# A change to a kernel

A Trainium2 kernel in raw Bass. Each change is traced through the code before it is run; then its result is given, and at the end why.

## The inputs

From the reference program:

~~~python
D_MODEL = 1024
BATCH = 1
SEQ = 512
DEPTH = 2
DEC_BATCH = 8
DEC_SEQ = 8
PAST_LEN = 2048
PAGE_SIZE = 128
N_MIXERS = 2
N_ATTN_LAYERS = (DEPTH + N_MIXERS - 1) // N_MIXERS
N_REC_LAYERS = DEPTH // N_MIXERS
N_HEADS = 16
QK_NOPE = 64
QK_ROPE = 32
V_HEAD = 64
Q_LORA = 512
KV_LORA = 256
ROPE_THETA = 10000.0
SOFTMAX_SCALE = (QK_NOPE + QK_ROPE) ** -0.5
Q_BLOCK = 128
LRU_WIDTH = D_MODEL
N_LRU_BLOCKS = 8
LRU_BLOCK = LRU_WIDTH // N_LRU_BLOCKS
LRU_C = 8.0
REC_CONV_W = 4
D_FF = 3 * D_MODEL
FFN_CONV_W = 3
EPS = 1e-6
kernel_name = "hybrid_mla_rglru_convffn_step"
~~~

The reference program's inputs, by name, type and shape:

~~~text
x_prompt: float32 [1, 512, 1024]
x_sample: float32 [8, 8, 1024]
cache_ckv: float32 [1, 160, 128, 256]
cache_krope: float32 [1, 160, 128, 32]
page_table: int32 [8, 16]
state_lru_h: float32 [1, 8, 1024]
state_lru_conv: float32 [1, 8, 3, 1024]
state_ffn_conv: float32 [2, 8, 2, 3072]
norm_mix: float32 [2, 1024]
norm_ffn: float32 [2, 1024]
attn_w_down: float32 [1, 1024, 800]
attn_g_q_lora: float32 [1, 512]
attn_w_uq: float32 [1, 512, 1536]
attn_g_kv_lora: float32 [1, 256]
attn_g_qn: float32 [1, 64]
attn_g_qr: float32 [1, 32]
attn_g_kn: float32 [1, 64]
attn_g_kr: float32 [1, 32]
attn_w_uk: float32 [1, 256, 16, 64]
attn_w_uv: float32 [1, 256, 16, 64]
attn_w_o: float32 [1, 1024, 1024]
rec_w_in: float32 [1, 1024, 2048]
rec_conv_w: float32 [1, 4, 1024]
rec_conv_b: float32 [1, 1024]
rec_w_a: float32 [1, 8, 128, 128]
rec_b_a: float32 [1, 8, 128]
rec_w_i: float32 [1, 8, 128, 128]
rec_b_i: float32 [1, 8, 128]
rec_lambda: float32 [1, 1024]
rec_w_out: float32 [1, 1024, 1024]
ffn_w_up: float32 [2, 1024, 6144]
ffn_conv_w: float32 [2, 3, 3072]
ffn_conv_b: float32 [2, 3072]
ffn_w_down: float32 [2, 3072, 1024]
~~~

## The kernel

This version passes the check below. Parts that the changes do not touch are left out, as marked.

~~~python
from contextlib import ExitStack
import concourse.bass as bass
from concourse import mybir
F32 = mybir.dt.float32
F32R = mybir.dt.float32r
I32 = mybir.dt.int32
BF16 = mybir.dt.bfloat16
ALU = mybir.AluOpType
ACT = mybir.ActivationFunctionType
AX = mybir.AxisListType
P = 128
D = 1024
DC = D // P
TP, NB, TS = 512, 8, 8
TN = NB * TS
T = TP + TN
HT = T // 2
NH, DN, DR, DV = 16, 64, 32, 64
QL, KL = 512, 256
HQ = NH * TS
PAGES, PAGE = 16, 128
SEQ_BLOCKS = PAGES + 1
# ... lines 23 to 50 left out
A_UK, A_CKV, A_OT, A_V, A_QC, A_P = 0, 5120, 8576, 13184, XN, AP_
# ... lines 52 to 56 left out
def build(nc, I, O):
    with ExitStack() as ctx:
        def sb(name, shape, dt=F32):
            return ctx.enter_context(nc.sbuf_tensor(name, shape, dt))
        def sem(name):
            return ctx.enter_context(nc.semaphore(name))
# ... lines 63 to 73 left out
        snew = sb("snew", [P, NB, HQ])
# ... lines 75 to 79 left out
        ps = ctx.enter_context(nc.psum_tensor("ps", [P, 8, 512], F32))
        def area(off, *dims, dt=F32):
            n = 1
            for d in dims:
                n *= d
            if dt is F32:
                v = arena[:, off:off + n]
            else:
                v = nc.alloc_sbuf_tensor_at(f"split_{off}_{n}", [P, n], dt, offset=arena_at + 4 * off)[:]
            if len(dims) == 2:
                return v.rearrange("p (a b) -> p a b", a=dims[0])
            if len(dims) == 3:
                return v.rearrange("p (a b c) -> p a b c", a=dims[0], b=dims[1])
            if len(dims) == 4:
                return v.rearrange("p (a b c d) -> p a b c d", a=dims[0], b=dims[1], c=dims[2])
            return v
# ... lines 96 to 121 left out
        def load_tile(sp, t, src, it=0):
# ... lines 123 to 127 left out
        def split_hi(act, t, it=0):
# ... lines 129 to 131 left out
            act.copy(whi[:, t % RING, :], raw[:, t % RING, :]).then_inc(w_hi, 1)
        def split_lo(pool, t, it=0):
# ... lines 134 to 136 left out
        def product(pe, out, wh, wl, xh, xl, first, last):
            for o, a, b in zip(out, xh, xl):
                pe.matmul(o, wh, a, start=first, stop=False)
# ... lines 140 to 147 left out
        def tile_product(pe, t, a, xh, xl, it=0, at=0, kn=8, ready=None, part=None):
# ... lines 149 to 159 left out
        def ones_product(pe, bank, m, src, first=True, last=True, n=P):
            for i in range(2):
                mm = pe.matmul(ps[0:n, bank + i, 0:HT], m, src[:, i * HT:(i + 1) * HT], start=first, stop=last)
# ... lines 163 to 210 left out
        def add_x(dve, t, d, it=0):
# ... lines 212 to 214 left out
        def x_added(eng, t, it=0):
            eng.wait_ge(acc_free[t % 2], (t + AOFF) // 2 + 1 + 2 * it)
        s_id, s_cst, s_nat, s_small = sem("s_id"), sem("s_cst"), sem("s_nat"), sem("s_small")
        s_x = [sem(f"s_x{i}") for i in range(5)]
# ... lines 219 to 226 left out
        def load_x(sp, i):
            if i < 4:
                sp.dma_start(xin[:, i, :], I["x_prompt"][0, i * P:(i + 1) * P, :]).then_inc(s_x[i], 16)
            else:
                sp.dma_start(xin[0:TN, 4, :], I["x_sample"].rearrange("b t d -> (b t) d")).then_inc(s_x[4], 16)
# ... lines 232 to 256 left out
        def transpose_inputs(pe):
# ... lines 258 to 263 left out
            for i in range(XTOK):
                n = P if i < 4 else TN
                pe.wait_ge(s_x[i], 16)
# ... lines 267 to 281 left out
        def input_squares(act):
            for i in range(XTOK):
                n = P if i < 4 else TN
                act.wait_ge(s_x[i], 16)
# ... lines 286 to 372 left out
        def down_high(act, c):
            act.wait_ge(d_f, c + 1)
            act.copy(cq_hi[:, c, :] if c < 4 else ckv_hi[:, c - 4, :], down_dst(c)).then_inc(d_hi, 1)
# ... lines 376 to 443 left out
        def rows_kept(act, a, g):
            act.wait_ge(on_ps, g + 1)
            b = 2 * (a % 2)
            act.copy(onat[:, 2 * g:2 * g + 2, :], ps[:, b:b + 2, 0:KL + DR]).then_inc(acc_free[a % 2], 1)
# ... lines 448 to 456 left out
        qc = area(A_QC, NH, T)
# ... lines 458 to 467 left out
        def load_uq(sp, t):
            sp.wait_ge(w_used, t - RING + 1)
            w = I["attn_w_uq"][0].rearrange("(k p) (h e) -> p k h e", p=P, e=DN + DR)
            for j in range(2):
                c = UQ_CHUNK[UQ_TILE.index(t) + j]
                for k in range(4):
                    dst = raw[:, t % 4, (4 * j + k) * P:(4 * j + k + 1) * P]
# ... lines 475 to 478 left out
                    sp.dma_start(dst.rearrange("p (h e) -> p h e", e=e), src).then_inc(w_loaded[t % 4], 16)
# ... lines 480 to 485 left out
        def uk_high(act, k):
            t = UK0 + k
            act.wait_ge(w_loaded[t % RING], loaded(t))
            act.copy(uk[:, 0, k, 0:768], raw[:, t % RING, 0:768])
            act.copy(uk[:, 0, k, 896:1152], raw[:, t % RING, 768:1024]).then_inc(w_hi, 1)
# ... lines 491 to 504 left out
        def uk_turned(act, k, a):
# ... lines 506 to 509 left out
            act.copy(wukT[:, :, k * P:(k + 1) * P], ps[:, b:b + 2, :].rearrange("p a (j n) -> p (a j) n", n=P))\
# ... lines 511 to 638 left out
        qs = area(A_P + 2048, NH, TN)
# ... lines 640 to 642 left out
        vals = area(A_V, 4, D)
# ... lines 644 to 699 left out
        def value_kept(eng, copy, i, s):
            eng.wait_ge(v_ps, i + 1)
            copy(vals[:, i // 2, (i % 2) * 512:(i % 2 + 1) * 512], ps[:, V_BANK[i], :]).then_inc(s, 1)
        def head_turn(v, j):
            k, odd = j // 2, j % 2
            return v[:, k, :, :].rearrange("p b (h o t) -> p b h o t", o=2, t=TS)[:, :, :, odd, :]
        def values_dve(dve):
# ... lines 707 to 709 left out
            dve.tensor_copy(snew[DN:DN + DR, :, :].rearrange("p b (h t) -> p b h t", h=NH),
# ... lines 711 to 735 left out
        def values_act(act):
# ... lines 737 to 739 left out
            value_kept(act, act.copy, 0, v_act)
            value_kept(act, act.copy, 1, v_act)
            uq_done(act, 11)
            key_root(act, 0)
            value_kept(act, act.copy, 4, v_act)
            value_kept(act, act.copy, 5, v_act)
            for j in range(4):
                act.wait_ge(qa_ps, j + 1)
                for b in range(NB):
                    ins = act.copy(head_turn(qabs[0], j)[:, b],
# ... lines 750 to 761 left out
        UNITS = 4 * NH
# ... lines 763 to 829 left out
        def prompt_pe(pe):
# ... lines 831 to 849 left out
            attend(pe, NH - 1)
        def prompt_act(act):
            for u in range(UNITS + LAG):
# ... lines 853 to 864 left out
                if u >= LAG:
# ... lines 866 to 868 left out
                    if qb == 0 and h >= 2:
                        act.wait_ge(p_o, h - 1)
                    act.copy(pT[:, h % 2, 0:qb + 1, qb * P:(qb + 1) * P],
                             ps[:, 2 + v % 2, 0:(qb + 1) * P].rearrange("p (k q) -> p k q", q=P)).then_inc(p_tev, 1)
        def prompt_dve(dve):
            for u in range(UNITS + 1):
                if u < UNITS:
                    h, qb = divmod(u, 4)
                    n = (qb + 1) * P
                    dve.wait_ge(p_s, u + 1)
                    if u >= 4:
                        dve.wait_ge(p_exp, u - 3)
                    dve.tensor_reduce(cols[:, u % 4:u % 4 + 1], ps[:, u % 2, 0:n], AX.X, ALU.max, negate=True)\
                       .then_inc(p_max, 1)
                if u >= 1:
                    v = u - 1
                    m = (v % 4 + 1) * P
                    dve.wait_ge(p_exp, v + 1)
                    dve.reciprocal(cols[:, 8 + v % 4:9 + v % 4], cols[:, 4 + v % 4:5 + v % 4]).then_inc(p_inv, 1)
                    dve.wait_ge(p_inv, v + 1)
                    dve.tensor_scalar(pr[v % 4][:, 0:m], pr[v % 4][:, 0:m], cols[:, 8 + v % 4:9 + v % 4], None,
                                      ALU.mult).then_inc(p_ok, 1)
                if u < UNITS:
                    if u % 8 == 1 and h // 2 < 7:
                        key_evacuate(dve, h // 2 + 1)
                    if u % 8 == 6 and h // 2 < 7:
                        key_norm(dve, h // 2 + 1)
                    if u % 8 == 7 and u >= 15:
                        outputs(dve, u // 8 - 1)
                    if u in (32, UNITS - 1):
                        new_block(dve, 0 if u == 32 else 1)
                    if u == 32:
                        dve.memset(cpg[:, 0:PAGES, KL:KL + 1], 1.0).then_inc(s_init, 1)
            outputs(dve, 7)
        def outputs(dve, j):
            dve.wait_ge(p_o, 2 * j + 2)
            if j == 0:
                dve.wait_ge(s_onat, 64)
            dve.tensor_copy(oT[:, j, 0:TP], ps[:, 6, :]).then_inc(p_oev, 1)
        def new_block(dve, g):
            dve.wait_ge(p_n, 8 * g + 8)
            for b in range(NB):
                ins = dve.tensor_tensor(snew[0:TN, b, g * 64:(g + 1) * 64].rearrange("p (h t) -> p h t", h=8),
                                        ps[0:TN, 7, :].rearrange("p (h b t) -> p b h t", h=8, b=NB)[:, b],
                                        nmask[:, b * TS:(b + 1) * TS].unsqueeze(1).to_broadcast([TN, 8, TS]), ALU.add)
            ins.then_inc(p_nev, 1)
        cpg = area(A_QC, 2 * PAGES, 260)
        s_all = [area(A_P + i * SEQ_BLOCKS * HQ, SEQ_BLOCKS, HQ) for i in range(2)]
        a_sb = [area(A_P + 2 * SEQ_BLOCKS * HQ + i * 512, 4, HQ) for i in range(2)]
        sqk = area(A_P + 2 * SEQ_BLOCKS * HQ + 1024, 2, 1024)
        ctxT = area(A_CKV, 2, NH, TN)
        ct_hi = area(A_CKV + 2048, 5, P, dt=F32R)
        ct_lo = area(A_CKV + 2048 + 5 * P, 5, P, dt=F32R)
        krp = sb("krp", [P, 8, DR])
        krT = sb("krT", [3 * DR, 2, P], F32R)
        qr_s = sb("qr_s", [3 * DR, 2, HQ], F32R)
        ssq = sb("ssq", [P, 2, 4 * NH])
        cx = area(A_V, KL)
# ... lines 927 to 938 stand in the diff
        g_ln, g_rs, g_s1, g_s = sem("g_ln"), sem("g_rs"), sem("g_s1"), sem("g_s")
        q_hi, q_lo = sem("q_hi"), sem("q_lo")
        x_max, x_mt, x_m, x_dg, x_mb, x_sub, x_exp, x_ctx, x_inv, x_cx, x_ct, x_cev = (
            sem("x_max"), sem("x_mt"), sem("x_m"), sem("x_dg"), sem("x_mb"), sem("x_sub"), sem("x_exp"),
            sem("x_ctx"), sem("x_inv"), sem("x_cx"), sem("x_ct"), sem("x_cev"))
        s_init = sem("s_init")
        def first(b):
            return isinstance(b, int) and b == 0
        def page_load(sp, b, par, i, free):
            page = sp.value_load(pt[0:1, bass.ds(b * PAGES + i, 1)], min_val=0, max_val=I["cache_ckv"].shape[1] - 1)
            src = I["cache_ckv"][0][bass.ds(page, 1), :, :].rearrange("a p c -> p (a c)")
            if free and i in (0, 2):
                sp.wait_ge(t_ps, b * PAGES + i // 2 - 3)
            elif (free and i >= 4) or i >= 8 or (par and not free):
                sp.wait_ge(t_ps, b * PAGES + i - 6)
            sp.dma_start(cpg[:, par * PAGES + i, 0:KL], src).then_inc(pg_in[i % 8], 16)
            src = I["cache_krope"][0][bass.ds(page, 1), :, :].rearrange("a p c -> p (a c)")
            sp.dma_start(krp[:, i % 8, :], src).then_inc(pg_in[i % 8], 16)
        def turn(pe, b, par, i):
            for j in range(1 if i % 4 else 4):
                pe.wait_ge(pg_in[(i + j) % 8], 32 * (b * 2 + i // 8 + 1))
            if i >= 2 or not first(b):
                pe.wait_ge(t_lo, b * PAGES + i - 1)
            bank = 3 + i % 2
            for k in range(2):
                mm = pe.transpose(ps[:, bank, k * P:(k + 1) * P], cpg[:, par * PAGES + i, k * P:(k + 1) * P], ident)
            if i % 4 == 0:
                mm = pe.transpose(ps[:, bank, 2 * P:3 * P],
                                  krp[:, i % 8:i % 8 + 4, :].rearrange("p a b -> p (a b)"), ident)
            mm.then_inc(t_ps, 1)
        def ct(v, i):
            at = 3 * (i % 2)
            return v[:, at:at + (3 if i % 4 == 0 else 2), :]
        def ct_all(v, i):
            return ct(v, i).rearrange("p a b -> p (a b)")
        def rope_rows(v, i):
            return f32(v[DR * (i % 4):DR * (i % 4 + 1), 2, :])
        def page_products(pe, b, par, i):
            pe.wait_ge(t_lo, b * PAGES + i + 1)
            later = i >= 1 or not first(b)
            if i == 0:
                pe.wait_ge(q_hi, b + 1)
                pe.wait_ge(q_lo, b + 1)
            c0 = [0, 384, 768 if par else 896]
            for j in range(3):
                if later:
                    pe.wait_ge(kb_sq, 3 * (b * PAGES + i) - 2 + j)
                    if j == 2:
                        pe.wait_ge(a_ev, b * PAGES + i)
                col = slice(c0[j], c0[j] + 384)
                for k in range(2):
                    pe.matmul(ps[:, j, 0:384], ct(ct_hi, i)[:, k, :], uk[:, 0, k, col], start=(k == 0), stop=False)
                    pe.matmul(ps[:, j, 0:384], ct(ct_hi, i)[:, k, :], uk[:, 1, k, col], start=False, stop=False)
                    mm = pe.matmul(ps[:, j, 0:384], ct(ct_lo, i)[:, k, :], uk[:, 0, k, col], start=False,
                                   stop=(k == 1))
                mm.then_inc(kb_mm, 1)
# ... lines 995 to 1002 stand in the diff
            if i == 3:
                pe.wait_ge(x_max, b + 1)
                pe.wait_ge(x_cev, b + 1)
                pe.transpose(ps[:, 7, 0:P], mx, ident).then_inc(x_mt, 1)
            if i == 5:
                pe.wait_ge(x_dg, b + 1)
# ... lines 1009 to 1015 stand in the diff
                    rhs = cpg[:, par * PAGES + k, 0:KL + 1] if k < PAGES else cnat[:, :]
                    mm = pe.matmul(ps[:, 7, 0:KL + 1], s_all[par][0:n, k, :], rhs, start=(k == 0),
                                   stop=(k == SEQ_BLOCKS - 1))
                if i == 13:
                    mm.then_inc(x_ctx, 1)
            if i == 15:
                pe.wait_ge(x_cx, b + 1)
                for k in range(2):
                    mm = pe.transpose(ps[:, 7, k * P:(k + 1) * P], cx[:, k * P:(k + 1) * P], ident)
                mm.then_inc(x_ct, 1)
        def seq_pe(pe, b, par, tail, last):
            for i in range(PAGES):
                if i < PAGES - 1:
                    turn(pe, b, par, i + 1)
                elif not last:
                    turn(pe, b + 1, 1 - par, 0)
                page_products(pe, b, par, i)
                if tail:
                    tail_pe(pe, b - 1, 1 - par, i)
        def hi_act(act, b, par, i):
            act.wait_ge(t_ps, b * PAGES + i + 1)
            if i >= 2 or not first(b):
# ... lines 1038 to 1051 stand in the diff
            act.activation(v, v, ACT.Ln, bias=EPS, scale=1.0 / DN).then_inc(g_ln, 1)
            act.wait_ge(g_ln, b * 4 + g + 1)
            act.activation(v, v, ACT.Exp, scale=-0.5).then_inc(g_rs, 1)
        def query_act(act, b, par, first):
            if not first:
                act.wait_ge(b_mm, PAGES * (b - 1))
            rope = snew[DN:DN + DR, bass.ds(b, 1), :].rearrange("p a q -> p (a q)")
            act.copy(qr_s[0:DR, par, :], rope)
            act.copy(qr_s[2 * DR:3 * DR, par, :], rope)
            c0 = 768 if par else 1152
            act.copy(uk[:, 0, :, c0:c0 + P], f32(qabs[0][:, :, bass.ds(b, 1), :]).rearrange("p k a q -> p k (a q)"))\
               .then_inc(q_hi, 1)
        def query_dve(dve, b, par, first):
            if not first:
                dve.wait_ge(kb_mm, 3 * PAGES * (b - 1))
                dve.wait_ge(b_mm, PAGES * (b - 1))
                dve.wait_ge(x_ctx, b - 1)
            c0 = 768 if par else 1152
            dve.tensor_copy(uk[:, 1, :, c0:c0 + P], f32(qabs[1][:, :, bass.ds(b, 1), :]).rearrange("p k a q -> p k (a q)"))
            dve.wait_ge(q_hi, b + 1)
            dve.tensor_tensor(qr_s[DR:2 * DR, par, :], snew[DN:DN + DR, bass.ds(b, 1), :].rearrange("p a q -> p (a q)"),
                              f32(qr_s[2 * DR:3 * DR, par, :]), ALU.subtract)
            dve.tensor_copy(s_all[par][0:TN, PAGES, :], snew[0:TN, bass.ds(b, 1), :].rearrange("p a q -> p (a q)"))\
# ... lines 1075 to 1080 stand in the diff
                    hi_act(act, b, par, i + 1)
                elif not last:
                    hi_act(act, b + 1, 1 - par, 0)
                for j in range(3):
                    act.wait_ge(kb_mm, 3 * (b * PAGES + i) + j + 1)
                    if j == 0 and (i >= 2 or not first(b)):
                        act.wait_ge(sq_ok, b * PAGES + i - 1)
                    if j < 2:
                        dst, src = sqk[:, i % 2, j * 384:(j + 1) * 384], ps[:, j, 0:384]
# ... lines 1090 to 1099 stand in the diff
            act.activation(v, v, ACT.Exp).then_inc(x_exp, 1)
        def lo_dve(dve, b, par, i):
            dve.wait_ge(t_hi, b * PAGES + i + 1)
            if i >= 2 or not first(b):
# ... lines 1104 to 1121 stand in the diff
            dve.tensor_tensor(flat, flat, ps[:, 5 + g % 2, :], ALU.add).then_inc(g_s, 1)
            dve.wait_ge(g_s, n + 1)
            if g == 0:
                if not (isinstance(b, int) and b == 0):
                    dve.wait_ge(x_max, b)
                dve.tensor_tensor(run, flat[:, 0:2 * P], flat[:, 2 * P:4 * P], ALU.max).then_inc(x_run, 1)
            else:
                for k in range(2):
                    dve.wait_ge(x_run, b * 8 + 2 * g - 1 + k)
                    dve.tensor_tensor(run, run, flat[:, 2 * k * P:2 * (k + 1) * P], ALU.max).then_inc(x_run, 1)
        def tail_dve(dve, b, par, i):
            if i == 2:
                dve.wait_ge(x_run, 8 * b + 7)
                dve.tensor_tensor(mx, run[:, 0:P], run[:, P:2 * P], ALU.max).then_inc(x_run, 1)
                dve.wait_ge(x_run, 8 * b + 8)
                dve.wait_ge(q_lo, b + 1)
                dve.tensor_tensor(mx, mx, s_all[par][:, PAGES, :], ALU.max).then_inc(x_max, 1)
            if i == 4:
                dve.wait_ge(x_mt, b + 1)
                dve.tensor_reduce(cols[:, 12:13], ps[:, 7, 0:P], AX.X, ALU.max).then_inc(x_m, 1)
                dve.wait_ge(x_m, b + 1)
# ... lines 1143 to 1151 stand in the diff
                dve.reciprocal(cols[:, 13:14], ps[:, 7, KL:KL + 1]).then_inc(x_inv, 1)
                dve.wait_ge(x_inv, b + 1)
                dve.tensor_scalar(cx, ps[:, 7, 0:KL], cols[:, 13:14], None, ALU.mult).then_inc(x_cx, 1)
            if i == 15:
                dve.wait_ge(x_ct, b + 1)
                for k in range(2):
                    ins = dve.tensor_copy(ctxT[:, k, :, bass.ds(b * TS, TS)],
                                          ps[:, 7, k * P:(k + 1) * P].rearrange("p (h t) -> p h t", t=TS))
                ins.then_inc(x_cev, 1)
        def seq_dve(dve, b, par, tail, last):
            for i in range(PAGES):
                if i < PAGES - 1:
                    lo_dve(dve, b, par, i + 1)
# ... lines 1165 to 1173 stand in the diff
                if i % 4 == 1 and (i > 1 or not first(b)):
                    if i == 1:
                        group_dve(dve, b - 1, 1 - par, 3)
                    else:
                        group_dve(dve, b, par, i // 4 - 1)
                if tail:
                    tail_dve(dve, b - 1, 1 - par, i)
                if i == 14 and not last:
                    query_dve(dve, b + 1, 1 - par, isinstance(b, int) and b == 0)
        LAST = NB - 1
        def sample_pe(pe):
            turn(pe, 0, 0, 0)
            pe.wait_ge(p_oev, 8)
            pe.wait_ge(p_nev, 2)
            pe.wait_ge(s_init, 2)
            seq_pe(pe, 0, 0, False, False)
            for r in range(3):
                seq_pe(pe, r * 2 + 1, 1, True, False)
                seq_pe(pe, r * 2 + 2, 0, True, False)
            seq_pe(pe, LAST, 1, True, True)
            for i in range(PAGES):
                tail_pe(pe, LAST, 1, i)
            pe.wait_ge(s_uv, 16)
            pe.wait_ge(x_cev, NB + 1)
            for h in range(NH):
                r = slice(DV * (h % 2), DV * (h % 2) + DV)
                for k in range(2):
                    mm = pe.matmul(ps[r, 0, (h // 2) * TN:(h // 2 + 1) * TN], uv2[:, k, h * DV:(h + 1) * DV],
                                   ctxT[:, k, h, :], start=(k == 0), stop=(k == 1))
            mm.then_inc(o_mm, 1)
        uv2 = area(A_UK, 2, D)
        o_hi, o_lo = h_hi, h_lo
        o_mm, o_ev = sem("o_mm"), sem("o_ev")
        def sample_act(act):
            hi_act(act, 0, 0, 0)
            act.wait_ge(qa_lo, 4)
            query_act(act, 0, 0, True)
            seq_act(act, 0, 0, False, False)
            with act.Fori(0, 3) as r:
                seq_act(act, r * 2 + 1, 1, True, False)
# ... lines 1214 to 1219 stand in the diff
                split_hi(act, WO0 + d)
            act.wait_ge(x_cev, NB + 1)
            for c in range(DC):
                if c == 0:
                    act.wait_ge(o_ev, 1)
                act.copy(o_hi[:, c, :], oT[:, c, :]).then_inc(d_hi, 1)
        def sample_dve(dve):
            dve.wait_ge(p_tev, UNITS)
            dve.wait_ge(p_o, NH)
            lo_dve(dve, 0, 0, 0)
            dve.memset(s_all[0][TN:P, PAGES, :], NEG).then_inc(x_cev, 1)
            dve.memset(s_all[1][TN:P, PAGES, :], NEG)
            dve.memset(cpg[:, PAGES:2 * PAGES, KL:KL + 1], 1.0).then_inc(s_init, 1)
            query_dve(dve, 0, 0, True)
            seq_dve(dve, 0, 0, False, False)
            with dve.Fori(0, 3) as r:
                seq_dve(dve, r * 2 + 1, 1, True, False)
                seq_dve(dve, r * 2 + 2, 0, True, False)
            seq_dve(dve, LAST, 1, True, True)
            group_dve(dve, LAST, 1, 3)
            for i in range(PAGES):
                tail_dve(dve, LAST, 1, i)
            dve.wait_ge(o_mm, 1)
            dve.tensor_copy(oT[:, :, TP:T], ps[:, 0, :].rearrange("p (c t) -> p c t", c=DC)).then_inc(o_ev, 1)
            for c in range(DC):
                dve.wait_ge(d_hi, c + 7)
                if c >= DC - 2:
                    dve.wait_ge(d_lo, c + 1)
                dve.tensor_tensor(o_lo[:, c, :], oT[:, c, :], f32(o_hi[:, c, :]), ALU.subtract).then_inc(d_lo, 1)
        def sample_sp(sp):
            sp.wait_ge(s_small, 16 * SMALL_DMAS)
            sp.wait_ge(p_n, 8)
            for b in range(2):
                if b:
                    sp.wait_ge(s_init, 2)
                for i in range(PAGES):
                    page_load(sp, b, b % 2, i, False)
            with sp.Fori(0, 3) as r:
                for par in range(2):
                    for i in range(PAGES):
                        page_load(sp, r * 2 + 2 + par, par, i, True)
            sp.wait_ge(kb_mm, 3 * PAGES * NB)
            sp.dma_start(uv2, I["attn_w_uv"][0].rearrange("(k p) h d -> p k (h d)", p=P)).then_inc(s_uv, 16)
        def proj_src(name):
            w = I[name][0].rearrange("(k p) n -> p k n", p=P)
            return lambda d: w[:, :, d * P:(d + 1) * P]
        def proj_act(act, t0, i, split):
            for d in range(DC):
                if t0 + d + LEAD > split:
                    split_hi(act, t0 + d + LEAD)
                x_added(act, t0 + d)
                norm_chunk_act(act, i, d)
        def proj_dve(dve, t0, i):
            for d in range(DC):
                add_x(dve, t0 + d, d)
                x_added(dve, t0 + d)
                norm_chunk_dve(dve, i, d)
        def proj_pool(pool, t0, i):
# ... lines 1278 to 1299 left out
        gb = area(R1, 2, GB + NB * (FW - 1 + TS))
        CBN = GB + NB * (FW - 1 + TS) - (FW - 1)
# ... lines 1302 to 1304 left out
        SG = FW - 1 + TS
        S = {k: sem(f"f_{k}") for k in ("nat", "par", "parev", "conv", "silu", "h", "ch", "tail", "tailev", "store")}
        def gate_out(dve, pr_, buf, pad, w):
            dve.tensor_tensor(buf[:, pad:pad + HT], ps[:, 2 * pr_, 0:HT], rs[0][:, 0:HT], ALU.mult)
            dve.tensor_tensor(buf[:, pad + HT:pad + TP], ps[:, 2 * pr_ + 1, 0:TP - HT], rs[0][:, HT:TP], ALU.mult)
            dst = buf[:, TP + pad:TP + pad + NB * w].rearrange("p (b t) -> p b t", t=w)[:, :, pad:pad + TS]
            return dve.tensor_tensor(dst, ps[:, 2 * pr_ + 1, TP - HT:HT].rearrange("p (b t) -> p b t", t=TS),
                                     rs[0][:, TP:T].rearrange("p (b t) -> p b t", t=TS), ALU.mult)
# ... lines 1313 to 1327 left out
        def ffn_pe(pe, l, t0, i):
            def up(s, r, first):
                for j in range(2):
                    t = t0 + 2 * j
                    it = s * 6 + r
                    tile_product(pe, t, t + AOFF, xn_hi, xn_lo, it,
                                 ready=norm_ready(pe, i) if first and j == 0 else None).then_inc(w_used, 1)
                    if first and j == 0:
# ... lines 1336 to 1364 left out
        def ffn_act(act, l, t0, i, nxt):
            def up(s, r, first):
                for j in range(2):
# ... lines 1368 to 1370 left out
                    if first and j == 0:
# ... lines 1372 to 1408 left out
        def ffn_dve(dve, l, t0, nxt):
# ... lines 1410 to 1415 left out
            def up(s, r):
                for j in range(2):
# ... lines 1418 to 1429 left out
                    dve.tensor_copy(last[:, FW - 1:FT].rearrange("p (w b) -> p b w", b=NB),
                                    gb[:, j, GB:GB + NB * SG].rearrange("p (b t) -> p b t", t=SG)[:, :, TS:SG])
# ... lines 1432 to 1444 left out
                    dve.tensor_tensor(hf[:, j, TP:T].rearrange("p (b t) -> p b t", t=TS),
                                      cb_new(j), ps[:, 2 * q + 1, TP - HT:HT].rearrange("p (b t) -> p b t", t=TS),
# ... lines 1447 to 1470 left out
        def cb_new(j):
            return cb[:, j, GB:GB + NB * SG].rearrange("p (b t) -> p b t", t=SG)[:, :, 0:TS]
        def tails_pe(pe, second):
# ... lines 1474 to 1477 left out
            for c in range(16, FC) if second else range(16):
                mm = pe.transpose(ps[0:2 * FT, 4 + c % 16 // 4, c % 4 * P:(c % 4 + 1) * P], ftail[:, c, :], ident)
                if c % 4 == 3:
                    mm.then_inc(S["tail"], 1)
        def tails_act(act, second):
            for c in range(4, FC // 4) if second else range(4):
                act.wait_ge(S["tail"], c + 1)
                act.copy(frow[0:2 * FT, c * 512:(c + 1) * 512], ps[0:2 * FT, 4 + c % 4, :]).then_inc(S["tailev"], 1)
# ... lines 1486 to 1495 left out
        XS = XP + TS
# ... lines 1497 to 1547 left out
        def prompt_new(v, off):
            return v[:, 0:TP], v[:, XW:XB].rearrange("p (b t) -> p b t", t=XS)[:, :, off:off + TS]
# ... lines 1550 to 1601 left out
        def rec_high(act, n):
            act.wait_ge(r_y, n + 1)
            act.copy(h_hi[:, n, :], yh).then_inc(r_yh, 1)
# ... lines 1605 to 1607 left out
        def rec_act(act):
            act.wait_ge(s_gw, 32)
            for g in range(2):
                act.copy(gw[:, g, 0, :, :].rearrange("p a b -> p (a b)"), gw_raw[:, g, :]).then_inc(res_h, 1)
            for n in range(DC + 1):
                if n < 2:
                    split_hi(act, xr_t(n) + LEAD)
                if n < DC:
# ... lines 1616 to 1618 left out
                    src, dst = prompt_new(xcv[:, n % 2, :], 0), xch[:, n % 2, :]
                    act.copy(dst[:, 0:TP], src[0])
                    act.copy(dst[:, TP:T].rearrange("p (b t) -> p b t", t=TS), src[1]).then_inc(r_hi, 1)
# ... lines 1622 to 1630 left out
        def rec_finish_dve(dve, n, ch):
            dve.wait_ge(r_ti, n + 1)
            xp_, xs_ = prompt_new(xcv[:, n % 2, :], 0)
            new = lambda v: v[:, TP:T].rearrange("p (b t) -> p b t", t=TS)
# ... lines 1635 to 1644 left out
            h0 = rpar[:, n, R_H:R_H + NB].unsqueeze(2)
            ch(dve.tensor_tensor(cols[:, 16:24].unsqueeze(2), a0, h0, ALU.mult))
            ch(dve.tensor_tensor(b0, b0, cols[:, 16:24].unsqueeze(2), ALU.add))
# ... lines 1648 to 1650 left out
            dve.tensor_copy(hl[:, n, 1:1 + NB].unsqueeze(2), new(mm_)[:, :, TS - 1:TS])
            dve.wait_ge(r_ge, n + 1)
            dve.tensor_tensor(yh, mm_, gl[:, n % 2, :], ALU.mult).then_inc(r_y, 1)
        def rec_dve(dve, ch):
            dve.memset(xrb[:, :, 0:XP], 0.0)
            for n in range(DC):
                t = xr_t(n)
                buf, out = xrb[:, n % 2, :], xcv[:, n % 2, 0:XC]
                if n == 0:
                    dve.wait_ge(n_rs, 3)
                ch(dve.tensor_copy(buf[:, XW:XB].rearrange("p (b t) -> p b t", t=XS)[:, :, 0:XP],
                                   rpar[:, n, R_CS:R_CS + NB * XP].rearrange("p (b w) -> p b w", b=NB)))
                dve.wait_ge(w_used, t + 1)
                gate_out(dve, t % 2, buf, XP, XS).then_inc(acc_free[t % 2], 1)
                dve.wait_ge(acc_free[t % 2], (t + AOFF) // 2 + 1)
                dve.tensor_copy(hl[:, n, 1 + NB:1 + NB + XP], buf[:, TP:XW])
                dve.tensor_copy(hl[:, n, 1 + NB + XP:HL].rearrange("p (w b) -> p b w", b=NB),
                                buf[:, XW:XB].rearrange("p (b t) -> p b t", t=XS)[:, :, TS:XS])
                ch(dve.tensor_scalar(out, buf[:, 0:XC], rpar[:, n, R_CW:R_CW + 1], rpar[:, n, R_CB:R_CB + 1],
                                     ALU.mult, ALU.add))
                for k in range(1, RW):
                    ins = dve.scalar_tensor_tensor(out=out, in0=buf[:, k:k + XC],
                                                   scalar=rpar[:, n, R_CW + k:R_CW + k + 1], in1=out,
                                                   op0=ALU.mult, op1=ALU.add)
                    if k < RW - 1:
                        ch(ins)
                ins.then_inc(r_conv, 1)
                dve.wait_ge(r_hi, n + 1)
                src, hi, lo = prompt_new(xcv[:, n % 2, :], 0), f32(xch[:, n % 2, :]), xcl[:, n % 2, :]
                dve.tensor_tensor(lo[:, 0:TP], src[0], hi[:, 0:TP], ALU.subtract)
                new = lambda v: v[:, TP:T].rearrange("p (b t) -> p b t", t=TS)
                dve.tensor_tensor(new(lo), src[1], new(hi), ALU.subtract).then_inc(r_lo, 1)
                if n >= 2:
                    rec_low(dve, n - 2)
                if n:
                    rec_finish_dve(dve, n - 1, ch)
            rec_low(dve, DC - 2)
            rec_finish_dve(dve, DC - 1, ch)
            rec_low(dve, DC - 1)
        def gw_pool(pool):
            for g in range(2):
                pool.wait_ge(res_h, g + 1)
                pool.tensor_tensor(gw[:, g, 1, :, :].rearrange("p a b -> p (a b)"), gw_raw[:, g, :],
                                   f32(gw[:, g, 0, :, :]).rearrange("p a b -> p (a b)"), ALU.subtract)\
                    .then_inc(res_l, 1)
        def states_pe(pe):
            for c in range(DC):
                mm = pe.transpose(ps[0:HL, 4 + c // 4, (c % 4) * P:(c % 4 + 1) * P], hl[:, c, :], ident)
            mm.then_inc(rp_ps, 1)
        def states_dve(dve):
            dve.wait_ge(rp_ps, 2)
            dve.tensor_copy(hn[0:HL, :].rearrange("p (a b) -> p a b", a=2), ps[0:HL, 4:6, :]).then_inc(rp_ev, 1)
        def rec_store(sp):
            sp.wait_ge(rp_ev, 2)
            sp.dma_start(O["lru_h_prompt"][0], hn[0:1, :]).then_inc(s_onat, 16)
            sp.dma_start(O["lru_h_sample"][0], hn[1:1 + NB, :]).then_inc(s_onat, 16)
            sp.dma_start(O["lru_conv_prompt"][0, 0], hn[1 + NB:1 + NB + XP, :]).then_inc(s_onat, 16)
            for w in range(XP):
# ... lines 1709 to 1715 stand in the diff
            pe.wait_ge(acc_free[1 - last % 2], (last - 1) // 2 + 1)
            for i in range(5):
                n = P if i < 4 else TN
                b = 2 * (i % 2)
                if i >= 2:
                    pe.wait_ge(xt_ev, XTOK + i - 1)
                for c in range(DC):
                    mm = pe.transpose(ps[0:n, b + c // 4, (c % 4) * P:(c % 4 + 1) * P], xT[:, c, i * P:i * P + n], ident)
                mm.then_inc(xt_ps, 1)
        def out_dve(dve):
            for i in range(5):
                n = P if i < 4 else TN
# ... lines 1728 to 1734 stand in the diff
            for i in range(5):
# ... lines 1736 to 1742 stand in the diff
            load_x(sp, 0)
            load_x(sp, 1)
            load_tile(sp, 0, down_src(0))
            for i in range(2, XTOK):
                load_x(sp, i)
            load_tile(sp, 1, down_src(1))
            sp.dma_start(cst[:, 2 * P:], I["consts"][:, 2 * P:]).then_inc(s_cst, 16)
            load_tile(sp, 2, down_src(2))
            load_tile(sp, 3, down_src(3))
            load_gains(sp)
            for t in range(4, UQ0):
                load_tile(sp, t, down_src(t))
            for t in range(UQ0, UK0):
                load_uq(sp, t)
            for k in range(2):
                load_latent(sp, UK0 + k, "attn_w_uk", k)
            load_uq(sp, UQ_TILE[11])
            for k in range(2):
                load_latent(sp, UV0 + k, "attn_w_uv", k)
            wo = proj_src("attn_w_o")
            for d in range(4):
                load_tile(sp, WO0 + d, wo(d))
            down_store(sp)
            sample_sp(sp)
            for d in range(4, DC):
                load_tile(sp, WO0 + d, wo(d))
            sp.wait_ge(x_ctx, NB)
            ffn_load(sp, 0, FFN0)
            rec_load(sp)
            out = proj_src("rec_w_out")
            for d in range(DC):
                load_tile(sp, OUT0 + d, out(d))
                if d == 3:
                    rec_store(sp)
            sp.wait_ge(s_onat, 160)
            ffn_load(sp, 1, FFN1)
# ... lines 1779 to 1786 stand in the diff
                split_lo(pool, t)
            for k in range(2):
# ... lines 1789 to 1794 stand in the diff
            ffn_pool(pool, FFN0, 2)
            gw_pool(pool)
            for t in range(REC0 + LEAD, OUT0 + LEAD):
                split_lo(pool, t)
            proj_pool(pool, OUT0, 3)
            ffn_pool(pool, FFN1, None)
        @block.scalar
        def _(act):
            act.preload_act_table_set("natural_log_exp_and_others")
            load_rows(act)
            input_squares(act)
            split_hi(act, 0)
            act.wait_ge(rp_ev, 1)
            act.wait_ge(xt_ev, XTOK)
            for c in range(DC):
                norm_high(act, 0, c)
                if c == 4:
                    split_hi(act, 1)
            input_root(act)
            down_act(act)
            decay_act(act)
            uq_act(act)
            values_act(act)
            prompt_act(act)
            sample_act(act)
            proj_act(act, WO0, 1, WO0 + LEAD - 1)
            ffn_act(act, 0, FFN0, 1, 2)
            rec_act(act)
            proj_act(act, OUT0, 3, OUT0 + LEAD)
            ffn_act(act, 1, FFN1, 3, None)
        @block.vector
        def _(dve):
            ch = Chain(dve, d_ch)
            keep_inputs(dve)
            down_dve(dve)
            uq_dve(dve)
            values_dve(dve)
            prompt_dve(dve)
            sample_dve(dve)
            proj_dve(dve, WO0, 1)
            decay_dve(dve, ch)
            ffn_dve(dve, 0, FFN0, 2)
            rec_dve(dve, ch)
            states_dve(dve)
            proj_dve(dve, OUT0, 3)
            ffn_dve(dve, 1, FFN1, None)
            out_dve(dve)
        @block.tensor
        def _(pe):
            transpose_inputs(pe)
            down_pe(pe)
            uq_pe(pe)
            values_pe(pe)
            prompt_pe(pe)
            sample_pe(pe)
            attention_out_pe(pe)
            ffn_pe(pe, 0, FFN0, 1)
            rec_pe(pe)
            rec_out_pe(pe)
# ... lines 1854 to 1860 left out
_OUTS = [("y_prompt", (1, TP, D)), ("y_sample", (NB, TS, D)), ("ckv_prompt", (1, 1, TP, KL)),
         ("krope_prompt", (1, 1, TP, DR)), ("ckv_sample", (1, NB, TS, KL)), ("krope_sample", (1, NB, TS, DR)),
# ... lines 1863 to 1865 left out
def constants():
# ... lines 1867 to 1873 left out
    same = i[:, None] // DR == i[None, :] // DR
# ... lines 1875 to 1879 left out
    ok = (j[:, None] // TS == j[None, :] // TS) & (j[:, None] <= j[None, :])
    c[:TN, C_NM:C_NM + TN] = np.where(ok, 0.0, NEG)
    pos = np.concatenate([np.arange(TP), PAGES * PAGE + np.arange(TN) % TS]).astype(np.float32)
# ... lines 1883 to 1893 left out
    arrays, I, O = {}, {}, {}
# ... lines 1895 to 1897 left out
        I[name] = nc.dram_tensor(f"in_{name}", a.shape, _mybir.dt.from_np(a.dtype), kind="ExternalInput").ap()
# ... lines 1899 to 1903 left out
~~~

## The check

Each version is built for the chip and then run in the instruction-level simulator with its race detector on. The run must end, and the outputs must be finite and agree with the reference within bounds. A version can fail by a data race, a semaphore race, a deadlock, NaN or inf, wrong values, a read of memory that it has not written, or a refusal by the build. The simulator fills memory that was never written with NaN and refuses most reads of bytes that still belong to an earlier tile. The race detector takes semaphore waits and drains, with what follows from them, as order. Queue order serves between TensorE's matmuls and transposes, except in the row-tile case below; on another engine it does not order a compute instruction's write after an earlier compute instruction's read, whatever the distance. It also counts as data races, when nothing orders them, two engines on one PSUM bank and 32-partition quadrant, reads included; two matmuls from different row tiles of one tiling mode into one bank and quadrant; and two Pool instructions in which different Q7 cores both read or both write the same 16 partitions, the cores being counted from each operand's start partition. A wait on an engine's compute instruction covers its earlier compute instructions. Most reads of SBUF or PSUM bytes last written under another tensor's name are refused, padding included.

## Change 1, to the kernel above

~~~diff
--- before.py
+++ after.py
@@ -927,12 +927,13 @@
         mx = area(A_V + 256, P)
         dg = area(A_V + 384, P)
         run = area(A_V + 512, 2 * P)
+        mb = area(A_V + 768, P)
         x_run = sem("x_run")
         PARTS = [range(0, 5), range(5, 9), range(9, 13), range(13, SEQ_BLOCKS)]
         def part(v, c):
             return v[:, PARTS[c][0]:PARTS[c][-1] + 1, :]
         pg_in = [sem(f"pg_in{i}") for i in range(8)]
-        kr_hi, kr_lo = sem("kr_hi"), sem("kr_lo")
+        kr_in, x_mbs = sem("kr_in"), sem("x_mbs")
         t_ps, t_hi, t_lo, kb_mm, kb_sq, a_ev, b_mm, sq_ok = (
             sem("t_ps"), sem("t_hi"), sem("t_lo"), sem("kb_mm"), sem("kb_sq"), sem("a_ev"), sem("b_mm"),
             sem("sq_ok"))
@@ -995,8 +996,7 @@
             g = i // 4
             if i % 4 == 0 and (g >= 2 or not first(b)):
                 pe.wait_ge(g_s, b * 4 + g - 1)
-            pe.wait_ge(kr_hi, b * PAGES + i + 1)
-            pe.wait_ge(kr_lo, b * PAGES + i + 1)
+            pe.wait_ge(kr_in, b * PAGES + i + 1)
             pe.matmul(ps[:, 5 + g % 2, (i % 4) * HQ:(i % 4 + 1) * HQ], krT[:, i % 2, :], qr_s[:, par, :],
                       start=True, stop=True).then_inc(b_mm, 1)
         def tail_pe(pe, b, par, i):
@@ -1009,7 +1009,7 @@
                 pe.matmul(ps[:, 7, P:2 * P], ones, dg, start=True, stop=True).then_inc(x_mb, 1)
             if 10 <= i <= 13:
                 if i == 10:
-                    pe.wait_ge(x_sub, 4 * b + 4)
+                    pe.wait_ge(x_mbs, b + 1)
                 pe.wait_ge(x_exp, 4 * b + i - 9)
                 for k in PARTS[i - 10]:
                     n = P if k < PAGES else TN
@@ -1038,14 +1038,8 @@
                 act.wait_ge(kb_mm, 3 * (b * PAGES + i - 1))
             n = 3 * P if i % 4 == 0 else KL
             if i % 4 == 0 and (i or not first(b)):
-                act.wait_ge(kr_hi, b * PAGES + i)
+                act.wait_ge(kr_in, b * PAGES + i)
             act.copy(ct_all(ct_hi, i), ps[:, 3 + i % 2, 0:n]).then_inc(t_hi, 1)
-            if i >= 2 or not first(b):
-                act.wait_ge(b_mm, b * PAGES + i - 1)
-            if i % 4 == 0:
-                act.wait_ge(t_hi, b * PAGES + i + 1)
-            act.copy(krT[0:DR, i % 2, :], rope_rows(ct_hi, i))
-            act.copy(krT[DR:2 * DR, i % 2, :], rope_rows(ct_hi, i)).then_inc(kr_hi, 1)
         def group_act(act, b, g):
             act.wait_ge(sq_ok, b * PAGES + 4 * g + 4)
             v = ssq[:, g % 2, :]
@@ -1075,6 +1069,8 @@
                .then_inc(q_lo, 1)
         def seq_act(act, b, par, tail, last):
             for i in range(PAGES):
+                if tail and i == 6:
+                    max_kept(act, b - 1)
                 if i == 8 and not last:
                     query_act(act, b + 1, 1 - par, isinstance(b, int) and b == 0)
                 if i < PAGES - 1:
@@ -1090,10 +1086,19 @@
                     else:
                         dst, src = sqk[:, i % 2, 768:1024], ps[:, 2, P * par:P * par + 256]
                     act.activation(dst, src, ACT.Square).then_inc(kb_sq, 1)
+                g, q0 = i // 4, 0 if par else 256
+                if i % 4 == 0 and (i >= 8 or not first(b)):
+                    act.wait_ge(g_s1, b * 4 + g - 1)
+                act.copy(a_sb[g % 2][:, i % 4, :], ps[:, 2, q0:q0 + HQ]).then_inc(a_ev, 1)
                 if i % 4 == 0 and (i or not first(b)):
                     group_act(act, b if i else b - 1, i // 4 - 1 if i else 3)
                 if tail and 7 <= i <= 10:
                     part_exp(act, b - 1, 1 - par, i - 7)
+        def max_kept(act, b):
+            act.wait_ge(x_mb, b + 1)
+            if not first(b):
+                act.wait_ge(x_sub, 4 * b)
+            act.copy(mb, ps[:, 7, P:2 * P]).then_inc(x_mbs, 1)
         def part_exp(act, b, par, c):
             act.wait_ge(x_sub, 4 * b + c + 1)
             v = part(s_all[par], c).rearrange("p a b -> p (a b)")
@@ -1104,18 +1109,40 @@
                 dve.wait_ge(b_mm, b * PAGES + i - 1)
             n = 3 * P if i % 4 == 0 else KL
             if i % 4 == 0 and (i or not first(b)):
-                dve.wait_ge(kr_lo, b * PAGES + i)
+                dve.wait_ge(kr_in, b * PAGES + i)
             dve.tensor_tensor(ct_all(ct_lo, i), ps[:, 3 + i % 2, 0:n], f32(ct_all(ct_hi, i)), ALU.subtract).then_inc(t_lo, 1)
-            if i % 4 == 0:
-                dve.wait_ge(t_lo, b * PAGES + i + 1)
-            dve.tensor_copy(krT[2 * DR:3 * DR, i % 2, :], rope_rows(ct_lo, i)).then_inc(kr_lo, 1)
+        def rope_pool(pool, b, i):
+            n = b * PAGES + i
+            pool.wait_ge(t_lo, n - i % 4 + 1)
+            if n >= 2:
+                pool.wait_ge(b_mm, n - 1)
+            if n:
+                pool.wait_ge(kr_in, n)
+            if n % 4 == 2 and n > 4:
+                pool.wait_ge(g_s1, n // 4 - 1)
+            pool.tensor_copy(krT[0:DR, i % 2, :], rope_rows(ct_hi, i))
+            pool.tensor_copy(krT[DR:2 * DR, i % 2, :], rope_rows(ct_hi, i))
+            pool.tensor_copy(krT[2 * DR:3 * DR, i % 2, :], rope_rows(ct_lo, i)).then_inc(kr_in, 1)
+        def group_pool(pool, b, g):
+            n = b * 4 + g
+            pool.wait_ge(kr_in, min(4 * n + 7, PAGES * NB))
+            pool.wait_ge(g_rs, n + 1)
+            pool.wait_ge(a_ev, 4 * n + 4)
+            if b >= 2:
+                pool.wait_ge(x_ctx, b - 1)
+            dst = s_all[b % 2][:, 4 * g:4 * g + 4, :].rearrange("p a (h t) -> p (a h) t", t=TS)
+            pool.tensor_tensor(dst, a_sb[g % 2].rearrange("p a (h t) -> p (a h) t", t=TS),
+                               ssq[:, g % 2, :].unsqueeze(2).to_broadcast([P, 4 * NH, TS]), ALU.mult).then_inc(g_s1, 1)
+        def sample_pool(pool):
+            rope_pool(pool, 0, 0)
+            for n in range(PAGES * NB):
+                if n + 1 < PAGES * NB:
+                    rope_pool(pool, (n + 1) // PAGES, (n + 1) % PAGES)
+                if n % 4 == 1 and n > 1:
+                    group_pool(pool, (n // 4 - 1) // 4, (n // 4 - 1) % 4)
+            group_pool(pool, LAST, 3)
         def group_dve(dve, b, par, g):
             n = b * 4 + g
-            dve.wait_ge(g_rs, n + 1)
-            dve.wait_ge(a_ev, b * PAGES + 4 * g + 4)
-            dst = s_all[par][:, 4 * g:4 * g + 4, :].rearrange("p a (h t) -> p (a h) t", t=TS)
-            dve.tensor_tensor(dst, a_sb[g % 2].rearrange("p a (h t) -> p (a h) t", t=TS),
-                              ssq[:, g % 2, :].unsqueeze(2).to_broadcast([P, 4 * NH, TS]), ALU.mult).then_inc(g_s1, 1)
             dve.wait_ge(g_s1, n + 1)
             dve.wait_ge(b_mm, b * PAGES + 4 * g + 4)
             flat = s_all[par][:, 4 * g:4 * g + 4, :].rearrange("p a q -> p (a q)")
@@ -1143,9 +1170,9 @@
                 dve.tensor_scalar(dg, ident, cols[:, 12:13], None, ALU.mult).then_inc(x_dg, 1)
             if 6 <= i <= 9:
                 if i == 6:
-                    dve.wait_ge(x_mb, b + 1)
+                    dve.wait_ge(x_mbs, b + 1)
                 v = part(s_all[par], i - 6)
-                dve.tensor_tensor(v, v, ps[:, 7, P:2 * P].unsqueeze(1).to_broadcast([P, len(PARTS[i - 6]), HQ]),
+                dve.tensor_tensor(v, v, mb.unsqueeze(1).to_broadcast([P, len(PARTS[i - 6]), HQ]),
                                   ALU.subtract).then_inc(x_sub, 1)
             if i == 14:
                 dve.wait_ge(x_ctx, b + 1)
@@ -1165,9 +1192,7 @@
                 elif not last:
                     lo_dve(dve, b + 1, 1 - par, 0)
                 n = b * PAGES + i
-                q0 = 0 if par else 256
                 dve.wait_ge(kb_sq, 3 * n + 3)
-                dve.tensor_copy(a_sb[(i // 4) % 2][:, i % 4, :], ps[:, 2, q0:q0 + HQ]).then_inc(a_ev, 1)
                 dve.tensor_reduce(ssq[:, (i // 4) % 2, (i % 4) * NH:(i % 4 + 1) * NH],
                                   sqk[:, i % 2, :].rearrange("p (h e) -> p h e", e=DN), AX.X, ALU.add)\
                    .then_inc(sq_ok, 1)
@@ -1214,6 +1239,7 @@
                 seq_act(act, r * 2 + 2, 0, True, False)
             seq_act(act, LAST, 1, True, True)
             group_act(act, LAST, 3)
+            max_kept(act, LAST)
             for c in range(4):
                 part_exp(act, LAST, 1, c)
             for d in range(LEAD):
@@ -1709,7 +1735,6 @@
                 row = 1 + NB + XP + w * NB
                 sp.dma_start(O["lru_conv_sample"][0, :, w, :], hn[row:row + NB, :]).then_inc(s_onat, 16)
         yn = area(R1, 2, D)
-        s_y = [sem("s_y0"), sem("s_y1")]
         def out_pe(pe):
             last = TILES - 1 + AOFF
             pe.wait_ge(acc_free[last % 2], last // 2 + 1)
@@ -1728,7 +1753,7 @@
                 b = 2 * (i % 2)
                 dve.wait_ge(xt_ps, XTOK + i + 1)
                 if i >= 2:
-                    dve.wait_ge(s_y[i % 2], 16 * (i // 2))
+                    dve.wait_ge(s_x[i % 2], 16 + 16 * (i // 2))
                 dve.tensor_copy(yn[0:n, i % 2, :].rearrange("p (a b) -> p a b", a=2), ps[0:n, b:b + 2, :])\
                    .then_inc(xt_ev, 1)
         def out_store(sp):
@@ -1736,7 +1761,7 @@
                 n = P if i < 4 else TN
                 sp.wait_ge(xt_ev, XTOK + i + 1)
                 dst = O["y_prompt"][0, i * P:(i + 1) * P, :] if i < 4 else O["y_sample"].rearrange("b t d -> (b t) d")
-                sp.dma_start(dst, yn[0:n, i % 2, :]).then_inc(s_y[i % 2], 16)
+                sp.dma_start(dst, yn[0:n, i % 2, :]).then_inc(s_x[i % 2], 16)
         @block.sync
         def _(sp):
             sp.dma_start(cst[:, 0:2 * P], I["consts"][:, 0:2 * P]).then_inc(s_id, 16)
@@ -1779,8 +1804,8 @@
             ffn_store(sp)
             out_store(sp)
             sp.wait_ge(S["store"], 96)
-            sp.wait_ge(s_y[0], 48)
-            sp.wait_ge(s_y[1], 32)
+            sp.wait_ge(s_x[0], 64)
+            sp.wait_ge(s_x[1], 48)
         @block.gpsimd
         def _(pool):
             for t in range(UK0):
@@ -1789,6 +1814,7 @@
                 uk_low(pool, k)
             for t in range(UQ_TILE[11], WO0):
                 split_lo(pool, t)
+            sample_pool(pool)
             for d in range(LEAD):
                 split_lo(pool, WO0 + d)
             proj_pool(pool, WO0, 1)
~~~

### Trace

1. Hunks in order.
- New area `mb = area(A_V + 768, P)`; `kr_hi, kr_lo` give way to `kr_in, x_mbs`.
- `page_products` waits on `kr_in`; `tail_pe` at i == 10 waits on `x_mbs` in place of `x_sub`.
- `hi_act` waits on `kr_in` and loses its two `krT` copies with their `b_mm` and `t_hi` waits.
- `seq_act` gains `max_kept` (bank 7 to `mb`) and the `a_sb` copy out of bank 2, after a `g_s1` wait.
- `lo_dve` loses its `krT` copy; new `rope_pool`, `group_pool`, `sample_pool` write `krT` and `s_all` on Pool.
- `group_dve` loses the multiply and its `g_rs`, `a_ev` waits; `tail_dve` reads `mb`; `seq_dve` loses the `a_sb` copy.
- `sample_act` gains `max_kept(act, LAST)`.
- `s_y` is replaced by `s_x[0]`, `s_x[1]`; the Pool program calls `sample_pool`.

2. Legality. Pool's operands are `krT`, `ct_hi`, `ct_lo`, `a_sb`, `ssq` and `s_all`, all SBUF, so Pool never meets PSUM. `mb` covers floats 768 to 895 of A_V, directly after `run` (512 to 767), in the F32 arena. `max_kept` writes it before `tail_dve` reads it, behind `x_mbs >= b + 1`. Pool now writes an F32R tile; `split_lo` is left out, so it gives no printed precedent, and the Trainium skill does not say.

3. Q7 cores in `rope_pool`. The Trainium skill, "GPSIMD Engine Reference", states that each core serves 16 partitions and that consecutive Pool instructions are no barrier between cores. The check counts cores from each operand's start partition. Question: do different cores meet on the same 16 partitions?
- `rope_rows(v, i)` starts at partition 32·(i % 4) and spans 32, so cores 0 and 1 read it.
- Copies one and two read the same `ct_hi` rows with the same cores: 0 on the first 16, 1 on the next.
- The three writes go to partitions 0–31, 32–63 and 64–95, which are disjoint.
- Page n + 1 reads and writes the same ranges only after `pool.wait_ge(kr_in, n)`, a wait on the previous call's last copy. Rope calls are ordered among themselves.

4. Cores between `group_pool` and `rope_pool`. In `group_pool` every operand starts at partition 0, so core 2 handles partitions 32–47, core 4 handles 64–79. In `rope_pool` core 0 writes partitions 32–47 and 64–79. The two kinds need an order between them.
- Loop n = 5: `rope_pool` page 6 (`kr_in` becomes 7), then `group_pool` group 0, which waits `kr_in >= 7`. Rope before group is ordered.
- Loop n = 6: `rope_pool` page 7 follows group 0 at once. Its waits are `t_lo >= 5`, `b_mm >= 6`, `kr_in >= 7`. The `g_s1` wait needs `n % 4 == 2`; 7 % 4 is 3, so it is skipped.
- The first wait that names group 0 is at page 10: `g_s1 >= 10 // 4 - 1 = 1`.
- Indirect order for page 7: `t_lo >= 5` is `lo_dve` of page 4, issued at i = 3, before `group_dve` at i = 5. `b_mm >= 6` is page 5; TensorE's first `g_s` wait is at i = 8. `kr_in >= 7` is the instruction before group 0. None follows `g_s1`.
- So group 0's multiply writes partitions 32–47 of `s_all` with core 2 while page 7's second copy writes partitions 32–47 of `krT` with core 0, unordered. Page 7's reads (partitions 96–111, core 0) also stand against group 0's reads of `a_sb` there (core 6).
- The check's wording names the same 16 partitions and does not name bytes. The explicit `kr_in` wait in `group_pool`, which shares no tensor with `rope_pool`, fits a rule by partition. On that reading this is a race on every schedule; a byte-overlap reading would clear it.

5. `ct` chunk 2, write after Pool's read. `ct(v, i)` for i % 4 == 0 rewrites chunk 2. `hi_act` and `lo_dve` at page n = 4, 8, ... wait `kr_in >= n`, which is page n − 1's copies, the last readers of the old rows. Pool reads after `t_lo >= n - i % 4 + 1`, and `lo_dve` itself waits on `t_hi`. `krT[:, i % 2]` is rewritten after `b_mm >= n - 1`, the matmul of page n − 2. All three pairs hold.

6. Bank 2 and `a_sb`. ScalarE now both squares and copies bank 2; TensorE's next j == 2 write waits `kb_sq` and `a_ev >= n`. For `a_sb[g % 2]`: b = 0, i = 8 waits `g_s1 >= 1` (group 0, same buffer); b = 1, i = 0 waits `g_s1 >= 3` (group 2). Correct. Group 0 is issued after page 6's rope, which needs `b_mm >= 5` and `t_lo >= 5`, both earlier than page 8, so no cycle forms.

7. `ssq`, whose reader moved to Pool. Group 2's first reduce (page 8) overwrites `ssq[:, 0]`. VectorE has passed `group_dve` group 0 at i = 5, with `dve.wait_ge(g_s1, n + 1)`, so the multiply is complete.

8. Bank 7. For sequence b: VectorE's reduce at i = 4, TensorE's `x_mb` matmul behind `x_dg`, ScalarE's copy behind `x_mb`, TensorE at i = 10 behind `x_mbs`. VectorE next touches the bank at i = 14 behind `x_ctx`. The removed `x_sub >= 4b + 4` wait guarded bank reads that no longer exist; each part still follows `x_exp`, which follows `x_sub`. `mb` is rewritten after `x_sub >= 4b`. With `b - 1` as a register the wait is the same. `max_kept` at i = 6 needs TensorE's tail of page 5, which needs `x_dg` from VectorE's i = 4; both come earlier.

9. `s_all[b % 2]` on Pool. For b ≥ 2 the wait `x_ctx >= b - 1` covers the old readers. For b = 0 and 1 the waits `g_rs` and `a_ev` follow TensorE's sample phase, which began behind `p_oev >= 8`. The `p_tev` order for the prompt's A_P buffers follows through ScalarE's later `g_rs` increments. Last trip: `min(4·31 + 7, 128) = 128`, the total of rope calls.

10. `s_x` reuse. Loads leave 16 each. Stores bring `s_x[0]` to 32, 48, 64 and `s_x[1]` to 32, 48. `out_dve` at i = 2 waits 32, i = 3 waits 32, i = 4 waits 48. Store i + 2 is issued after `xt_ev` of a copy that waited for store i, so one store per semaphore is in flight. The final 64 and 48 agree.

11. Weighing. Counts, bank guards and semaphore reuse close. The open place is step 4: the `g_s1` wait sits at pages with n % 4 == 2, while the rope call that follows each `group_pool` has n % 4 == 3. The forecast is a Pool core race between group 0's multiply and page 7's copies, first met in sequence 0. A build refusal of the F32R write on Pool is a lesser possibility.

Verdict before the run: it fails with a data race (chance of passing: 27 in 100).

### Result

The version failed with a data race.

~~~text
RaceCondition: Serialization hazard (Pool instruction with Q7 core 6 reading SBUF partitions 96-111 then Pool instruction with Q7 core 0 reading SBUF partitions 96-111): the earlier instruction is Pool instruction #46 and engine Pool is only synchronized with Pool instructions through #45 when the current instruction issues; two Q7 cores both reading, or both writing, the same 16 SBUF partitions at the same time can corrupt data and hang the Pool engine (seen on trn2 hardware). Make the Pool engine wait for the earlier instruction's completion before it issues the current one.
Earlier instruction:
I-2074 :  PL TensorTensor wait:S[a_ev]>=4 out=[dt.float32@arena_set+26496:[[33920, 128], [1, 512]]] in=[dt.float32@arena_set+30848:[[33920, 128], [1, 512]], dt.float32@ssq_set:[[128, 128], [1, 64], [0, 8]]] op=AluOpType.mult  update:S[g_s1]++1
Current instruction:
I-2078 :  PL TensorCopy wait:S[kr_in]>=7 out=[dt.float32r@krT_set+128:[[256, 32], [1, 128]]] in=[dt.float32@split_7168_640_60_set+61696:[[640, 32], [1, 128]]] 
~~~

## Trying a fix

Step 4 found it: instruction #46 (I-2074) is group 0's multiply, whose core 6 reads partitions 96-111; I-2078 is page 7's first rope copy, read there by core 0 behind only kr_in>=7. The wait belongs on every page 4k + 7, demanding g_s1 >= n // 4.

~~~diff
--- before.py
+++ after.py
@@ -1119,6 +1119,6 @@
             if n:
                 pool.wait_ge(kr_in, n)
-            if n % 4 == 2 and n > 4:
-                pool.wait_ge(g_s1, n // 4 - 1)
+            if n % 4 == 3 and n > 4:
+                pool.wait_ge(g_s1, n // 4)
             pool.tensor_copy(krT[0:DR, i % 2, :], rope_rows(ct_hi, i))
             pool.tensor_copy(krT[DR:2 * DR, i % 2, :], rope_rows(ct_hi, i))
~~~

Pages 7, 11, ..., 127 now wait for g_s1 counts 1 to 31, each the group just issued, so the old wait at page 10 is already implied. Group k needs g_rs from ScalarE's page 4k + 4, which does not need rope page 4k + 7, so no cycle forms. The last group has no rope call after it. A second fault, hidden behind this early stop, is the main remaining risk. Chance of passing: 85 in 100.

The patched version passed the check.

The pass confirms that the moved wait closes the reported pair and that the check finds no further fault behind it; the patched version was not run on a chip. It cures the fault and keeps the whole change. It gives up the overlap of each page 4k + 7 copy with the multiply before it. One correction: "behind only kr_in>=7" leaves out page 7's waits `t_lo >= 5` and `b_mm >= 6`, neither of which follows the multiply.

## Why change 1 failed

The rule comes from the message and the check's description: two Pool instructions in which different Q7 cores both read, or both write, the same 16 partitions need a wait or an explicit drain between them, whatever the tensors. Before the change the multiply ran on VectorE and the `krT` copies on ScalarE and VectorE, so no Q7 cores met.

The message reports corruption and hangs seen on trn2. This kernel was not run on hardware.

The trace in hindsight. Step 4 decided it, though it led with the write pair on partitions 32–47. That pair has the same cause; the moved wait precedes all three copies, so the patched version is free of it.

Step 3 is false in "Page n + 1 reads and writes the same ranges": the writes repeat, but the reads start at 32·(i % 4), so page 6 reads 64–95 and page 7 reads 96–127.

The runs settle two doubts: the rule goes by partition, not bytes, and the build accepts Pool's F32R write. Step 9's order for the prompt's A_P buffers rested in part on left-out lines. Its words that the sample phase "began behind `p_oev >= 8`" are loose: `sample_pe` issues `turn(pe, 0, 0, 0)` before that wait, though the page products, which `a_ev` and `g_rs` follow, do come after it.

To carry over. When work moves to Pool and instructions whose operands start at different partitions are interleaved, unroll the issue loop. Wherever different cores both read, or both write, the same 16 partitions, check that a wait or an explicit drain before the later instruction covers the earlier one, directly or through what follows from it, even where they share no tensor. Test a modular condition on a wait against the index that really follows in the queue.
